# A change to a kernel

A Trainium2 kernel in raw Bass. Each change is traced through the code before it is run; then its result is given, and at the end why.

## The inputs

From the reference program:

~~~python
D_MODEL = 1024
BATCH = 1
SEQ = 1024
DEPTH = 1
DEC_BATCH = 8
DEC_SEQ = 1
PAST_LEN = 2048
PAGE_SIZE = 128
HEAD_DIM = 64
MIX_WIDTH = D_MODEL
N_HEADS_A = MIX_WIDTH // 2 // HEAD_DIM
N_HEADS_B = MIX_WIDTH // 2 // HEAD_DIM
N_KV_B = N_HEADS_B // 4
GQA_GROUP = N_HEADS_B // N_KV_B
A_PATTERNS = ((128, 1), (512, 4), (2048, 16))
A_WINDOW_MAX = 2048
B_WINDOW = 128
BLK = 128
D_FF = 2816
NUM_BUCKETS = 32
MAX_DISTANCE = 2048
N_HEADS_TOTAL = N_HEADS_A + N_HEADS_B
ALPHA = (2 * DEPTH) ** 0.25
BETA = (8 * DEPTH) ** -0.25
LN_EPS = 1e-5
NEG = -1e30
SCALE = HEAD_DIM ** -0.5
PROJ_COLS = 3 * N_HEADS_A * HEAD_DIM + N_HEADS_B * HEAD_DIM + 2 * N_KV_B * HEAD_DIM
kernel_name = "hymba_dilated_swa_sink_macaron_deepnorm_step"
~~~

The reference program's inputs, by name, type and shape:

~~~text
x_prompt: float32 [1, 1024, 1024]
x_sample: float32 [8, 1, 1024]
cache_a_k: float32 [1, 8, 2048, 8, 64]
cache_a_v: float32 [1, 8, 2048, 8, 64]
cache_b_k: float32 [1, 8, 128, 2, 64]
cache_b_v: float32 [1, 8, 128, 2, 64]
c_prompt: float32 [1, 1024]
c_sample: float32 [8, 1024]
rel_bias: float32 [32, 16]
w_ada: float32 [1, 1024, 9216]
b_ada: float32 [1, 9216]
ffn1_wg: float32 [1, 1024, 2816]
ffn1_wu: float32 [1, 1024, 2816]
ffn1_wd: float32 [1, 2816, 1024]
w_in: float32 [1, 1024, 2304]
w_out: float32 [1, 1024, 1024]
sinks: float32 [1, 8]
ffn2_wg: float32 [1, 1024, 2816]
ffn2_wu: float32 [1, 1024, 2816]
ffn2_wd: float32 [1, 2816, 1024]
ln_g: float32 [1, 3, 1024]
ln_b: float32 [1, 3, 1024]
~~~

## The kernel

This version passes the check below. Parts that the changes do not touch are left out, as marked.

~~~python
import math
from contextlib import ExitStack
import numpy as np
import concourse.bass as bass
from concourse import mybir
P = 128
D = 1024
KT = D // P
TP = 1024
NS = 8
T = TP + NS
TB = TP // P
NG = 3
TG = T // NG
# ... lines 15 to 17 left out
CH = FT // 2
# ... lines 19 to 25 stand in the diff
ALPHA = 2.0 ** 0.25
# ... lines 27 to 37 left out
    def at(self, name, shape, dtype, offset):
        size = 4 * int(np.prod(shape[1:]))
        assert offset % 32 == 0 and self.base + offset + size <= self.nc.sbuf_usable_end, (name, offset, size)
        return self.nc.alloc_sbuf_tensor_at(name, shape, dtype, offset=self.base + offset)
def up32(n):
    return (n + 31) // 32 * 32
class Numbers:
    def __init__(self, steps):
        self.of = {s: n + 1 for n, s in enumerate(steps)}
        self.total = len(self.of)
    def __getitem__(self, step):
        return self.of[step]
# ... lines 50 to 63 left out
def constants():
    hot = np.zeros((33, 4, EXT), np.float32)
    for kind, step in enumerate(STEPS_OF):
# ... lines 67 to 73 left out
    for j in range(EXTA):
        dist = TP - 1 - j
        times = sum(0 <= dist <= P * step and dist % step == 0 for step in STEPS_OF[:3])
        if times:
            joint[t5_bucket(np.array(dist)), j] = 8.0
            joint[32, j] = 8.0 * math.log(times)
        else:
            joint[32, j] = 8.0 * NEG
    rows = np.arange(NS * NH)
    who = np.concatenate([rows[:, None] // NH == np.arange(NS), rows[:, None] % NH == np.arange(NH),
                          rows[:, None] % NH // 4 == np.arange(2)], 1).astype(np.float32)
    return {"const_hot": hot, "const_joint": joint, "const_who": who}
def build(nc, io):
    ctx = ExitStack()
    with ctx:
        arena = Arena(nc)
        def sem(name):
            return ctx.enter_context(nc.semaphore(name))
        def dram(name, shape):
            return nc.dram_tensor(name, shape, F32, kind="Internal").ap()
        off = 0
        Y = arena.at("Y", [P, KT, T], F32, off); off += 4 * KT * T
        HOFF = off
        Hhi = arena.at("Hhi", [P, KT, T], F32R, off); off += 4 * KT * T
        Hlo = arena.at("Hlo", [P, KT, T], F32R, off); off += 4 * KT * T
        WOFF = off
        Whi, Wlo = [], []
        wbytes = 4 * KT * P
# ... lines 102 to 107 left out
        RAW = []
        for i in range(3):
            RAW.append(arena.at(f"RAW{i}", [P, KT, P], F32, off)); off += wbytes
        ident = arena.at("ident", [P, P], F32, off); off += 4 * P
# ... lines 112 to 124 left out
        BIG = off
        projT = arena.at("projT", [P, PT, T], F32, BIG)
        PROJ_END = BIG + up32(4 * PT * T)
# ... lines 128 to 140 left out
        ADA = []
# ... lines 142 to 164 left out
        bank = [psum[:, i, :] for i in range(8)]
        MISC = 7
        def group(g):
            return slice(g * TG, (g + 1) * TG)
        def mm3(pe, out, whi, wlo, xhi, xlo, first, last):
            pe.matmul(out, whi, xhi, start=first, stop=False)
            pe.matmul(out, whi, xlo, start=False, stop=False)
            return pe.matmul(out, wlo, xhi, start=False, stop=last)
# ... lines 173 to 180 left out
        raw_in = [sem(f"raw_in{i}") for i in range(3)]
        out_stored = sem("out_stored")
# ... lines 183 to 203 left out
        W = {"ffn1": ffn[1].w, "proj": Stream("proj"), "wout": Stream("wout"), "ffn2": ffn[2].w}
# ... lines 205 to 213 left out
        proj_done, proj_evac = sem("proj_done"), sem("proj_evac")
# ... lines 215 to 217 left out
        ln_lo, ln_y, ln_small = (sem(x) for x in ("ln_lo", "ln_y", "ln_small"))
# ... lines 219 to 222 left out
            def at(self, g):
                return NG * self.i + g + 1
# ... lines 225 to 229 left out
        ln = {i: Norm(i) for i in (1, 2, 3)}
        MEAN_BANK, VAR_BANK = (0, 1, 2), (7, 6, 5)
        INPUT = {"ffn1": init, "proj": ln[1], "ffn2": ln[2]}
        block = ctx.enter_context(nc.Block())
# ... lines 234 to 239 left out
        def split_lo(pool, phase, slot, raw, q):
            pool.wait_ge(W[phase].hi, q + 1)
            pool.tensor_tensor(Wlo[slot][:, :, :], RAW[raw][:, :, :], Whi[slot][:, :, :].bitcast(F32),
                               ALU.subtract).then_inc(W[phase].ready, 1)
# ... lines 244 to 249 left out
        def ffn_fetch_chunk(sp, x, c, slots=range(6)):
# ... lines 251 to 423 left out
            def step(ins):
                prep_steps[0] += 1
                ins.then_inc(mod_prep, 1)
                dve.wait_ge(mod_prep, prep_steps[0])
# ... lines 428 to 477 left out
            def step(ins):
                small_steps[0] += 1
                ins.then_inc(ln_small, 1)
                dve.wait_ge(ln_small, small_steps[0])
# ... lines 482 to 585 left out
        def norm_pool(pool, n, split_after=None):
            for g in range(NG):
                for half in range(2):
                    ks = slice(4 * half, 4 * half + 4)
                    pool.wait_ge(ln_hi, n.half_at(g, half))
                    pool.tensor_tensor(Hlo[:, ks, group(g)], NT[g % 2][:, ks, :], Hhi[:, ks, group(g)].bitcast(F32),
                                       ALU.subtract).then_inc(ln_lo, 1)
                if split_after and g in split_after:
                    ffn_split_lo(pool, ffn[1], 0, split_after[g])
        win = io["w_in"][0].rearrange("(k p) n -> p k n", p=P)
        def pair_split_hi(act, phase, done, i, j):
# ... lines 597 to 632 stand in the diff
                sp.wait_ge(W["wout"].ready, 2 * i + j + 1)
                cols = bass.ds((2 * i + j) * P, P)
                sp.dma_start(RAW[j][:, 0:4, :], wout[0:4 * P, cols].rearrange("(k p) n -> p k n", p=P)).then_inc(raw_in[j], 16)
                for s in range(2):
                    rows = wout[(4 + 2 * s) * P:(6 + 2 * s) * P, cols].rearrange("(t p) n -> p t n", p=HD)
                    sp.dma_start(RAW[j][HD * s:HD * s + HD, 4:8, :], rows).then_inc(raw_in[j], 16)
        out_ready, out_pe, out_act = sem("out_ready"), sem("out_pe"), sem("out_act")
        out_slot = [sem(f"out_slot{i}") for i in range(4)]
        OUT_BANKS = ((3, 4), (0, 1))
# ... lines 642 to 666 left out
        VT = arena.at("VT", [P, TB, 10, HD], F32, o); o += 4 * TB * 10 * HD
        BIASA = arena.at("BIASA", [P, NH, TP], F32, o); o += 4 * NH * TP
        tail = o
# ... lines 670 to 674 left out
        U_NEG = arena.at("U_NEG", [P, 3, NH], F32, o); o += 96
# ... lines 676 to 681 left out
        PTB = [arena.at(f"PTB{i}", [P, 2, 2, 4, P], F32, WOFF + 8192 * i) for i in range(2)]
        PTA0 = arena.at("PTA0", [P, 2, 4, 512], F32, BIG + 4 * T * TVA)
# ... lines 684 to 694 stand in the diff
        s_done, s_read, exp_done = sem("s_done"), sem("s_read"), sem("exp_done")
        sink_sum, sink_exp, den_sum, rden_done, normed = (sem(x) for x in (
            "sink_sum", "sink_exp", "den_sum", "rden_done", "normed"))
        t_done, pv_done, o_evac_b, o_evac_a = sem("t_done"), sem("pv_done"), sem("o_evac_b"), sem("o_evac_a")
# ... lines 699 to 710 left out
            return [(e, list(range(4 * c, min(4 * c + 4, i + 1)))) for e in range(2) for c in range(steps(u))]
# ... lines 712 to 717 stand in the diff
            if u >= UNITS or st >= steps(u):
# ... lines 719 to 832 left out
        def turn_evac(eng, u, half):
            i = u % TB
            for n, (e, kbs) in enumerate(pieces(u)):
# ... lines 836 to 838 left out
                eng.wait_ge(t_done, p + 1)
                if is_b(u):
                    if u >= 2:
                        eng.wait_ge(pv_done, u - 1)
# ... lines 843 to 848 stand in the diff
                        eng.wait_ge(pv_done, TB)
                    if s and t == 0 and kbs[0] >= 4:
                        eng.wait_ge(s_read, 2 * STEP_AT[TB])
                    table = PTA0 if s == 0 else PTA1 if kbs[0] < 4 else PTA2
                    dst = table[:, e, 0:len(kbs), (i % 4) * P:(i % 4 + 1) * P]
                    src = bank[4 + p % 2][:, 0:len(kbs) * P].rearrange("p (k q) -> p k q", q=P)
                if p % 2:
                    eng.tensor_copy(dst, src).then_inc(t_evac[1], 1)
                else:
                    eng.activation(dst, src, ACT.Copy).then_inc(t_evac[0], 1)
        def values_pe(pe, u):
# ... lines 860 to 862 left out
            pe.wait_ge(t_evac[0], (PIECE_AT[u + 1] + 1) // 2)
# ... lines 864 to 872 stand in the diff
                    for e in range(2):
                        last = pe.matmul(out[HD * e:HD * e + HD, :], VT[:, i + 1 - nb + kb, NH + e, :],
                                         PTB[u % 2][:, kb, e, :, :].rearrange("p t q -> p (t q)"),
                                         start=(kb == 0), stop=(kb == nb - 1))
            else:
                t, s = u // TB - 1, i // 4
                for kb in range(4 * s + 4):
                    lo = max(0, kb - 4 * s) * P
# ... lines 881 to 885 left out
        def outs_act(act, u):
# ... lines 887 to 899 stand in the diff
                                      ACT.Copy)
            last.then_inc(mix_split_hi, 1)
        def attention_pe(pe):
            for u in range(2):
# ... lines 904 to 913 stand in the diff
                for st in range(2):
                    scores_dve(dve, u, st)
            recip_dve(dve, 0)
            for u in range(UNITS):
                scores_dve(dve, u + 2, 0)
                turn_evac(dve, u, 0)
                scores_dve(dve, u + 2, 1)
# ... lines 921 to 926 stand in the diff
                for e in range(2):
                    exp_act(act, u, e)
            for u in range(UNITS):
                for half in range(2):
                    turn_evac(act, u, half)
# ... lines 932 to 960 stand in the diff
                sp.dma_start(io["bk_prompt"][0, 0].rearrange("t h d -> t (h d)"), KST[3][:, 512:640]).then_inc(out_stored, 16)
# ... lines 962 to 980 stand in the diff
        SR = arena.at("SR", [ROWS, 4, P + 1], F32, o); o += up32(16 * (P + 1))
        SBIAS = arena.at("SBIAS", [ROWS, 4, P + 1], F32, o); o += up32(16 * (P + 1))
        SV1 = arena.at("SV1", [ROWS, 64], F32, o); o += 256
# ... lines 984 to 1000 stand in the diff
        samp_done, new_out, new_in = (sem(x) for x in ("samp_done", "new_out", "new_in"))
        q_spread, q_copied, prd_own = sem("q_spread"), sem("q_copied"), sem("prd_own")
        samp_in = [sem(f"samp_in{i}") for i in range(3)]
        sampv_in = [sem(f"sampv_in{i}") for i in range(3)]
        BY_DVE = (2, 5)
        samp_tables = sem("samp_tables")
        prd_done, red_done, sampv_done = sem("prd_done"), sem("red_done"), sem("sampv_done")
        def cache_rows(name, n, step):
            rows = io[name][0, n].rearrange("(p s) h d -> p s (h d)", s=step)
# ... lines 1010 to 1014 left out
        def keys_sp(sp, n):
            if n >= 3:
                sp.wait_ge(red_done, n - 2)
            samp_load(sp, "k", n, n % 3, samp_in[n % 3])
        def samp_values_sp(sp, n):
            if n < 3:
                sp.wait_ge(red_done, max(m for m in range(NS) if m % 3 == n) + 1)
            else:
# ... lines 1023 to 1035 stand in the diff
                                                     [[0, NS], [EXT, NH], [1, P + 1]])).then_inc(samp_tables, 16)
        def samp_new_sp(sp):
            sp.wait_ge(samp_dve, samp_at["new"])
            sp.dma_start(new_rows.rearrange("a (n h) -> n a h", h=NH), SNEWT[:, :, :]).then_inc(new_out, 16)
            sp.wait_ge(new_out, 16)
            for a in range(2):
                sp.dma_start(SV1[:, 14 + a:15 + a], bass.AP(new_rows.tensor, a * ROWS, [[1, ROWS], [1, 1]])).then_inc(new_in, 16)
        def samp_products(eng, n):
# ... lines 1044 to 1046 left out
            if n >= 2:
                eng.wait_ge(red_done, n - 1)
# ... lines 1049 to 1051 left out
            for g in range(2):
                last = eng.tensor_tensor(PRDB[n % 2][:, 4 * g:4 * g + 4, :],
                                         QB[n % 2][:, :].rearrange("p (t s d) -> p s t d", s=2, d=HD)[:, g],
# ... lines 1055 to 1062 stand in the diff
                samp_products(dve, n)
                dve.wait_ge(prd_own, BY_DVE.index(n) + 1)
            else:
                dve.wait_ge(prd_done, n + 1 - sum(m < n for m in BY_DVE))
            dve.tensor_reduce(sT[:, 0:3, n, :], SK[n % 3][:, 0:1536].rearrange("p (s h d) -> p s h d", s=3, h=NH),
# ... lines 1068 to 1145 stand in the diff
            step("newc", dve.tensor_tensor(SR[:, 3, P:], SBIAS[:, 3, P:], SV1[:, 15:16], ALU.add))
            step("max_a", dve.tensor_reduce(SV1[:, 0:1], SR[:, 0:3, :].rearrange("p s k -> p (s k)"), AXX, ALU.max))
            step("max_b", dve.tensor_reduce(SV1[:, 1:2], SR[:, 3, :], AXX, ALU.max))
# ... lines 1149 to 1154 stand in the diff
            step("p_a", dve.tensor_scalar(SR[:, 0:3, :], SR[:, 0:3, :], SV1[:, 6:7], None, ALU.mult))
# ... lines 1156 to 1185 stand in the diff
            act.activation(flat, flat, ACT.Exp, bias=SV1[:, 2:3], scale=SCALE, accum_out=SV1[:, 4:5])
            act.activation(SR[:, 3, :], SR[:, 3, :], ACT.Exp, bias=SV1[:, 3:4], scale=SCALE, accum_out=SV1[:, 5:6])
            act.activation(SV1[:, EXPSINK], SV1[:, SINK], ACT.Exp, bias=SV1[:, 3:4]).then_inc(samp_act, 1)
        def out_half(eng, b, half):
            rows = P if b < TB else NS
            dst = OUTT[b % 4] if b < TB else OUTS
            eng.wait_ge(out_pe, b + 1)
            if 4 <= b < TB:
                eng.wait_ge(out_slot[b % 4], 16 * (b // 4))
            src = bank[OUT_BANKS[b % 2][half]][0:rows, :]
# ... lines 1196 to 1202 left out
        def _(sp):
# ... lines 1204 to 1245 left out
                ada_fetch(sp, 15, 8 + half, half)
# ... lines 1247 to 1276 stand in the diff
                wout_fetch(sp, i)
# ... lines 1278 to 1280 left out
            for b in range(TB):
                sp.wait_ge(out_ready, b + 1)
                sp.dma_start(io["y_prompt"][0, b * P:(b + 1) * P, :], OUTT[b % 4][:, :]).then_inc(out_slot[b % 4], 16)
# ... lines 1284 to 1289 left out
        def _(pool):
# ... lines 1291 to 1308 left out
            ffn_pool(pool, ffn[1], CH - 1, False)
# ... lines 1310 to 1319 stand in the diff
            for g in range(NG):
# ... lines 1321 to 1338 left out
        def _(act):
# ... lines 1340 to 1348 left out
            act.activation(Y[:, :, TP:], bank[6][:, 0:KT * NS].rearrange("p (k n) -> p k n", n=NS),
                           ACT.Copy).then_inc(setup_act, 1)
# ... lines 1351 to 1356 left out
            act.wait_ge(ffn[1].up_done, 6 * CH + 6)
# ... lines 1358 to 1374 stand in the diff
            mix_hi(act, 0)
# ... lines 1376 to 1393 left out
        def _(dve):
# ... lines 1395 to 1431 left out
            norm_dve(dve, ln[1])
# ... lines 1433 to 1440 stand in the diff
            samples_in(dve)
# ... lines 1442 to 1458 left out
        def _(pe):
# ... lines 1460 to 1502 left out
            ffn_pe(pe, ffn[1], 9)
# ... lines 1504 to 1524 stand in the diff
            norm_pe(pe, ln[2])
# ... lines 1526 to 1529 left out
            for b in range(TB + 1):
                cols = slice(b * P, (b + 1) * P) if b < TB else slice(TP, T)
                rows = P if b < TB else NS
# ... lines 1533 to 1539 left out
def kernel(**inputs):
# ... lines 1541 to 1545 left out
    arrays, io = {}, {}
# ... lines 1547 to 1549 left out
        io[name] = nc.dram_tensor(f"in_{name}", a.shape, _mybir.dt.from_np(a.dtype), kind="ExternalInput").ap()
    for name, shape in OUTPUTS:
        io[name] = nc.dram_tensor(f"out_{name}", shape, _mybir.dt.float32, kind="ExternalOutput").ap()
# ... lines 1553 to 1555 left out
~~~

## The check

Each version is built for the chip and then run in the instruction-level simulator with its race detector on. The run must end, and the outputs must be finite and agree with the reference within bounds. A version can fail by a data race, a semaphore race, a deadlock, NaN or inf, wrong values, a read of memory that it has not written, or a refusal by the build. The simulator fills memory that was never written with NaN and refuses most reads of bytes that still belong to an earlier tile.

## Change 1, to the kernel above

~~~diff
--- before.py
+++ after.py
@@ -19,7 +19,7 @@
 HD = 64
 NH = 8
 PT = 18
-TQA, TKA, TVA, TQB, TKB, TVB = 0, 4, 8, 12, 16, 17
+TQA, TQB, TKA, TKB, TVA, TVB = 0, 4, 8, 12, 13, 17
 MODS = 9
 MT = MODS * KT
 NC1 = 1 + NS
@@ -597,36 +597,44 @@
             if done is not None:
                 act.wait_ge(done, NG * (2 * i + j) - NG)
             split_hi(act, phase, j, j, i)
+        def tile_pe(pe, phase, done, evac, i, j, h_numbers, h_sem):
+            pe.wait_ge(W[phase].ready, 2 * i + j + 3)
+            for g in range(NG):
+                pe.wait_ge(h_sem, h_numbers[g])
+                u = NG * j + g
+                pe.wait_ge(evac, 6 * i + u + 1)
+                for k in range(KT):
+                    last = mm3(pe, bank[u][:, 0:TG], Whi[j][:, k, :], Wlo[j][:, k, :],
+                               Hhi[:, k, group(g)], Hlo[:, k, group(g)], k == 0, k == KT - 1)
+                last.then_inc(done, 1)
         def pair_pe(pe, phase, done, evac, i, h_numbers, h_sem):
             for j in range(2):
-                pe.wait_ge(W[phase].ready, 2 * i + j + 3)
-                for g in range(NG):
-                    pe.wait_ge(h_sem, h_numbers[g])
-                    u = NG * j + g
-                    pe.wait_ge(evac, 6 * i + u + 1)
-                    for k in range(KT):
-                        last = mm3(pe, bank[u][:, 0:TG], Whi[j][:, k, :], Wlo[j][:, k, :],
-                                   Hhi[:, k, group(g)], Hlo[:, k, group(g)], k == 0, k == KT - 1)
-                    last.then_inc(done, 1)
-        def proj_fetch(sp, i):
-            for j in range(2):
-                sp.wait_ge(W["proj"].ready, 2 * i + j + 1)
-                for k in (0, 4):
-                    sp.dma_start(RAW[j][:, k:k + 4, :], win[:, k:k + 4, bass.ds((2 * i + j) * P, P)]).then_inc(raw_in[j], 16)
-        def query_b_fetch(sp, t):
-            q, raw = TQB + t, t % 2
+                tile_pe(pe, phase, done, evac, i, j, h_numbers, h_sem)
+        SOURCE = {TKB: 16, TVB: 17}
+        SOURCE.update({TQA + t: t for t in range(4)})
+        SOURCE.update({TKA + t: 4 + t for t in range(4)})
+        SOURCE.update({TVA + t: 8 + t for t in range(4)})
+        def tile_fetch(sp, q):
+            raw = q % 2
             sp.wait_ge(W["proj"].ready, q + 1)
-            for s in range(2):
-                col = TQB * P + (4 * s + t) * HD
-                sp.dma_start(RAW[raw][:, :, HD * s:HD * s + HD], win[:, :, col:col + HD]).then_inc(raw_in[raw], 16)
+            if TQB <= q < TQB + 4:
+                for s in range(2):
+                    col = 12 * P + (4 * s + q - TQB) * HD
+                    sp.dma_start(RAW[raw][:, :, HD * s:HD * s + HD], win[:, :, col:col + HD]).then_inc(raw_in[raw], 16)
+                return
+            for k in (0, 4):
+                sp.dma_start(RAW[raw][:, k:k + 4, :], win[:, k:k + 4, SOURCE[q] * P:SOURCE[q] * P + P]
+                             ).then_inc(raw_in[raw], 16)
+        def tile_act(act, i, j, more):
+            for g in range(NG):
+                act.wait_ge(proj_done, 6 * i + NG * j + g + 1)
+                act.activation(projT[:, bass.ds(2 * i + j, 1), group(g)], bank[NG * j + g][:, 0:TG],
+                               ACT.Copy).then_inc(proj_evac, 1)
+            if more:
+                pair_split_hi(act, "proj", proj_done, i + 1, j)
         def proj_act(act, i, more):
             for j in range(2):
-                for g in range(NG):
-                    act.wait_ge(proj_done, 6 * i + NG * j + g + 1)
-                    act.activation(projT[:, bass.ds(2 * i + j, 1), group(g)], bank[NG * j + g][:, 0:TG],
-                                   ACT.Copy).then_inc(proj_evac, 1)
-                if more:
-                    pair_split_hi(act, "proj", proj_done, i + 1, j)
+                tile_act(act, i, j, more)
         wout = io["w_out"][0]
         def wout_fetch(sp, i):
             for j in range(2):
@@ -684,11 +692,12 @@
         PTA1 = arena.at("PTA1", [P, 2, 4, 512], F32, WOFF)
         PTA2 = arena.at("PTA2", [P, 2, 4, 512], F32, BIG + 4 * T * TVB)
         KST = [arena.at(f"KST{i}", [P, 10 * HD], F32, PROJ_END + 2560 * i) for i in range(4)]
-        RS = arena.at("RS", [NS, PT * P], F32, WOFF)
         new_rows = dram("new_rows", (2, NS * NH))
+        y_rows = dram("y_rows", (P, KT * T))
+        y_saved, y_back = sem("y_saved"), sem("y_back")
         akp = io["ak_prompt"][0, 0].rearrange("t h d -> t (h d)")
         av_heads = io["av_prompt"][0, 0]
-        kv_turned, kv_evac = sem("kv_turned"), sem("kv_evac")
+        kv_turned, k_evac, v_evac = sem("kv_turned"), sem("k_evac"), sem("v_evac")
         k_stored = [sem(f"k_stored{i}") for i in range(4)]
         v_stored = sem("v_stored")
         bb_in, ba_in, nsink_set = sem("bb_in"), sem("ba_in"), sem("nsink_set")
@@ -712,6 +721,8 @@
         STEP_AT = [sum(steps(v) for v in range(u)) for u in range(UNITS + 1)]
         PIECE_AT = [sum(len(pieces(v)) for v in range(u)) for u in range(UNITS + 1)]
         GROUP_END = list(range(TB)) + [TB + TB * t + 4 * s + 3 for t in range(4) for s in range(2)]
+        def out_bank(w):
+            return 6 if w < TB else 6 + w % 2
         def slot(u, e):
             return SLOT[(2 * u + e) % 6]
         def scores_pe(pe, u, st):
@@ -843,6 +854,8 @@
                     dst, src = PTB[u % 2][:, kbs[0], e, :, :].rearrange("p t q -> p (t q)"), bank[4 + p % 2]
                 else:
                     t, s = u // TB - 1, i // 4
+                    if u == TB:
+                        eng.wait_ge(samp_done, 1)
                     if t:
                         eng.wait_ge(pv_done, TB + 2 * (t - 1) + s + 1)
                     elif s:
@@ -864,9 +877,11 @@
             pe.wait_ge(t_evac[1], PIECE_AT[u + 1] // 2)
             if w >= TB + 2:
                 pe.wait_ge(o_evac_a, w - TB - 1)
-            elif w >= 2:
-                pe.wait_ge(o_evac_b, w - 1)
-            out = bank[6 + w % 2]
+            elif w == TB + 1:
+                pe.wait_ge(samp_done, 1)
+            elif w:
+                pe.wait_ge(o_evac_b, w)
+            out = bank[out_bank(w)]
             if is_b(u):
                 nb = min(i, 1) + 1
                 for kb in range(nb):
@@ -887,13 +902,13 @@
             if u >= 0 and is_b(u):
                 act.wait_ge(pv_done, u + 1)
                 act.activation(projT[:, TQB:TQB + 4, u * P:(u + 1) * P],
-                               bank[6 + u % 2].rearrange("p (t q) -> p t q", q=P), ACT.Copy).then_inc(o_evac_b, 1)
+                               bank[out_bank(u)].rearrange("p (t q) -> p t q", q=P), ACT.Copy).then_inc(o_evac_b, 1)
         def outs_dve(dve, u):
             if u in GROUP_END and not is_b(u):
                 w = GROUP_END.index(u)
                 t, s = u // TB - 1, u % TB // 4
                 dve.wait_ge(pv_done, w + 1)
-                dve.tensor_copy(projT[:, TQA + t, s * 512:(s + 1) * 512], bank[6 + w % 2]).then_inc(o_evac_a, 1)
+                dve.tensor_copy(projT[:, TQA + t, s * 512:(s + 1) * 512], bank[out_bank(w)]).then_inc(o_evac_a, 1)
         def mix_hi(act, g):
             for half, tile in enumerate((TQA, TQB)):
                 last = act.activation(Hhi[:, 4 * half:4 * half + 4, group(g)], projT[:, tile:tile + 4, group(g)],
@@ -904,10 +919,16 @@
                 for st in range(2):
                     scores_pe(pe, u, st)
             for u in range(UNITS):
+                if u == 2:
+                    samp_rows_turn_pe(pe)
                 for half in range(2):
                     scores_pe(pe, u + 2, half)
                     turn_pe(pe, u, half)
+                    if u == 7 and half == 0:
+                        samp_out_pe(pe)
                 values_pe(pe, u - 1)
+                if 3 <= u < 6:
+                    samp_values_pe(pe, range(3 * u - 9, min(3 * u - 6, NS)))
             values_pe(pe, UNITS - 1)
         def attention_dve(dve):
             for u in range(2):
@@ -921,6 +942,8 @@
                 recip_dve(dve, u + 1)
                 turn_evac(dve, u, 1)
                 outs_dve(dve, u - 1)
+                if u in SAMPLE_STEPS:
+                    SAMPLE_STEPS[u](dve)
             outs_dve(dve, UNITS - 1)
         def attention_act(act):
             for u in range(2):
@@ -932,29 +955,36 @@
                 for e in range(2):
                     exp_act(act, u + 2, e)
                 outs_act(act, u - 1)
+                if u == 0:
+                    samp_act_run(act)
         def attention_pool(pool):
             for u in range(UNITS):
                 norm_unit_pool(pool, u)
         def kv_pe(pe, b):
-            if b:
-                pe.wait_ge(kv_evac, 2 * b)
+            if b == 1:
+                pe.wait_ge(samp_dve, samp_at["rows2"])
+            if b >= 2:
+                pe.wait_ge(k_evac, b - 1)
+                pe.wait_ge(v_evac, b - 1)
             for which, tiles in enumerate((list(range(TKA, TKA + 4)) + [TKB], list(range(TVA, TVA + 4)) + [TVB])):
                 for n, t in enumerate(tiles):
-                    last = pe.transpose(bank[2 * which + n // 4][:, (n % 4) * P:(n % 4 + 1) * P],
+                    last = pe.transpose(bank[4 * (b % 2) + 2 * which + n // 4][:, (n % 4) * P:(n % 4 + 1) * P],
                                         projT[:, t, b * P:(b + 1) * P], ident[:, :])
             last.then_inc(kv_turned, 1)
         def kv_act(act, b):
             act.wait_ge(kv_turned, b + 1)
             if b >= 4:
                 act.wait_ge(k_stored[b % 4], 16)
-            act.activation(KST[b % 4][:, 0:512], bank[0], ACT.Copy)
-            act.activation(KST[b % 4][:, 512:640], bank[1][:, 0:P], ACT.Copy).then_inc(kv_evac, 1)
+            act.activation(KST[b % 4][:, 0:512], bank[4 * (b % 2)], ACT.Copy)
+            act.activation(KST[b % 4][:, 512:640], bank[4 * (b % 2) + 1][:, 0:P], ACT.Copy).then_inc(k_evac, 1)
         def kv_dve(dve, b):
-            dve.wait_ge(kv_evac, 2 * b + 1)
-            dve.tensor_copy(VT[:, b, 0:NH, 0:HD], bank[2].rearrange("p (h a) -> p h a", a=HD))
-            dve.tensor_copy(VT[:, b, NH:, 0:HD], bank[3][:, 0:P].rearrange("p (h a) -> p h a", a=HD)).then_inc(kv_evac, 1)
+            dve.wait_ge(kv_turned, b + 1)
+            low, high = bank[4 * (b % 2) + 2], bank[4 * (b % 2) + 3]
+            dve.tensor_copy(VT[:, b, 0:NH, 0:HD], low.rearrange("p (h a) -> p h a", a=HD))
+            dve.tensor_copy(VT[:, b, NH:, 0:HD], high[:, 0:P].rearrange("p (h a) -> p h a", a=HD)).then_inc(v_evac, 1)
         def kv_sp(sp, b):
-            sp.wait_ge(kv_evac, 2 * b + 2)
+            sp.wait_ge(k_evac, b + 1)
+            sp.wait_ge(v_evac, b + 1)
             sp.dma_start(akp[b * P:(b + 1) * P, :], KST[b % 4][:, 0:512]).then_inc(k_stored[b % 4], 16)
             sp.dma_start(av_heads[b * P:(b + 1) * P, :, :], VT[:, b, 0:NH, 0:HD]).then_inc(v_stored, 16)
             if b == TB - 1:
@@ -962,19 +992,19 @@
                 sp.dma_start(io["bv_prompt"][0, 0], VT[:, b, NH:, 0:HD]).then_inc(out_stored, 16)
         def table_b_sp(sp):
             sp.wait_ge(bias_spread, 32)
+            sp.wait_ge(red_done, NS)
             sp.dma_start(BIASB[:, :, :], bass.AP(bias_rows.tensor, P - 1, [[NH * EXT - 1, P], [EXT, NH], [1, 2 * P]])).then_inc(bb_in, 16)
             sp.dma_start(sinkb[:, :], bass.AP(io["sinks"].tensor, 0, [[0, P], [1, NH]])).then_inc(bb_in, 16)
         def table_a_sp(sp):
             sp.dma_start(BIASA[:, :, :], bass.AP(joint_rows.tensor, P - 1, [[NH * EXTA - 1, P], [EXTA, NH], [1, TP]])).then_inc(ba_in, 16)
         KC = 3 * NH * HD + 2 * HD
-        SK = [arena.at("SK0", [P, KC], F32, WOFF + 4 * PT * P), arena.at("SK1", [P, KC], F32, WOFF + 4 * PT * P + 4 * KC),
-              arena.at("SK2", [P, KC], F32, tail)]
-        PRDB = [arena.at(f"PRDB{i}", [P, NH, HD], F32, tail + 4 * KC + 2048 * i) for i in range(2)]
-        assert tail + 4 * KC + 4096 + 2048 <= tail + 12 * TP + 512
-        o = WOFF + 4 * PT * P + 8 * KC
-        QA = [arena.at("QA0", [P, NH * HD], F32, o), arena.at("QA1", [P, NH * HD], F32, o + 4096)]
-        QB = [arena.at("QB0", [P, NH * HD], F32, o + 2048), arena.at("QB1", [P, NH * HD], F32, tail + 4 * KC + 4096)]
-        assert o + 6144 <= WOFF + 7 * wbytes
+        SK = [arena.at(f"SK{i}", [P, KC], F32, 4 * KC * i) for i in range(3)]
+        RS = arena.at("RS", [NS, PT * P], F32, 12 * KC)
+        assert 12 * KC + 4 * PT * P <= 4 * KT * T
+        PRDB = [arena.at(f"PRDB{i}", [P, NH, HD], F32, WOFF + 4 * wbytes + 2 * wbytes + 2048 * i) for i in range(2)]
+        o = PROJ_END + 10240
+        QA = [arena.at(f"QA{i}", [P, NH * HD], F32, o + 4096 * i) for i in range(2)]
+        QB = [arena.at(f"QB{i}", [P, NH * HD], F32, o + 4096 * i + 2048) for i in range(2)]
         ROWS = NS * NH
         sT = arena.at("sT", [P, 4, NS, NH], F32, SILUOFF)
         o = BIG + 4 * T * TVA
@@ -984,17 +1014,17 @@
         NEW = arena.at("NEW", [NS, 2, NH, HD], F32, o); o += 4 * 2 * NH * HD
         SNEWT = arena.at("SNEWT", [NS, 2, NH], F32, o); o += 4 * 2 * NH
         MA = arena.at("MA", [ROWS, NH, HD], F32, o); o += 4 * NH * HD
-        MB = arena.at("MB", [ROWS, NH, HD], F32, o); o += 4 * NH * HD
+        MB = arena.at("MB", [P, NH, HD], F32, o); o += 4 * NH * HD
         assert o <= BIG + 4 * T * (TVA + 4)
         o = PROJ_END
         PZ = arena.at("PZ", [P, NS, 4, ROWS], F32, o); o += 4 * NS * 4 * ROWS
         PN = arena.at("PN", [NS, 2, ROWS], F32, o); o += 8 * ROWS
         assert o <= PROJ_END + 10592
         o = BIG + 4 * T * TVB
-        OBG = arena.at("OBG", [ROWS, 2, HD], F32, o)
-        OBS = arena.at("OBS", [ROWS, HD], F32, o + 512)
+        OBG = arena.at("OBG", [P, 2, HD], F32, o)
+        OBS = arena.at("OBS", [P, HD], F32, o + 512)
         DN = arena.at("DN", [ROWS, 2, NS], F32, o + 768)
-        who = arena.at("who", [ROWS, NS + NH + 2], F32, o + 832)
+        who = arena.at("who", [P, NS + NH + 2], F32, o + 832)
         MAX_, NEGM, DEN, RDEN = (slice(2 * i, 2 * i + 2) for i in range(4))
         SINK, SINK8, EXPSINK = (slice(i, i + 1) for i in (11, 12, 13))
         samp_pe, samp_act, samp_dve = sem("samp_pe"), sem("samp_act"), sem("samp_dve")
@@ -1023,13 +1053,14 @@
                 sp.wait_ge(sampv_done, n - 2)
             samp_load(sp, "v", n, n % 3, sampv_in[n % 3])
         def samp_outs_sp(sp):
-            sp.wait_ge(samp_dve, samp_at["rows"])
+            sp.wait_ge(samp_dve, samp_at["rows2"])
             for name, t, w in (("ak_sample", TKA, 4), ("av_sample", TVA, 4), ("bk_sample", TKB, 1), ("bv_sample", TVB, 1)):
                 sp.dma_start(io[name][0].rearrange("n t h d -> (n t) (h d)"), RS[:, t * P:(t + w) * P]).then_inc(out_stored, 16)
         def samp_tables_sp(sp):
             sp.wait_ge(kv_turned, TB)
             sp.wait_ge(bias_out, 80)
-            sp.dma_start(who[:, :], io["const_who"]).then_inc(samp_tables, 16)
+            for h in (0, ROWS):
+                sp.dma_start(who[h:h + ROWS, :], io["const_who"]).then_inc(samp_tables, 16)
             sp.dma_start(SV1[:, SINK], bass.AP(io["sinks"].tensor, 0, [[0, NS], [1, NH], [1, 1]])).then_inc(samp_tables, 16)
             for k in range(4):
                 sp.dma_start(SBIAS[:, k, :], bass.AP(bias_heads.tensor, k * NH * EXT + P - 1,
@@ -1055,8 +1086,11 @@
                                          k[:, g:g + 1, :].to_broadcast([P, 4, HD]), ALU.mult)
             last.then_inc(prd_own if n in BY_DVE else prd_done, 1)
         def samp_prod_pool(pool):
-            for n in range(NS):
-                if n not in BY_DVE:
+            for q in range(8, PT + 1):
+                if q < PT:
+                    split_lo(pool, "proj", q % 2, q % 2, q)
+                n = q - 11
+                if 0 <= n < NS and n not in BY_DVE:
                     samp_products(pool, n)
         def samp_sum_dve(dve, n):
             if n in BY_DVE:
@@ -1068,78 +1102,98 @@
                               AXX, ALU.add)
             dve.tensor_reduce(sT[:, 3, n, :], PRDB[n % 2][:, :, :], AXX, ALU.add).then_inc(red_done, 1)
         def spread_pe(pe, n):
-            if n >= 2:
-                pe.wait_ge(q_copied, n - 1)
+            if n:
+                pe.wait_ge(q_copied, n)
+            else:
+                pe.wait_ge(samp_dve, samp_at["rows1"])
             one = ident[0:NS, n:n + 1].to_broadcast([NS, P])
-            pe.matmul(bank[4 + 2 * (n % 2)], one, RS[:, TQA * P:(TQA + 4) * P], start=True, stop=True)
-            pe.matmul(bank[5 + 2 * (n % 2)], one, RS[:, TQB * P:(TQB + 4) * P], start=True, stop=True).then_inc(q_spread, 1)
+            pe.matmul(bank[6], one, RS[:, TQA * P:(TQA + 4) * P], start=True, stop=True)
+            pe.matmul(bank[7], one, RS[:, TQB * P:(TQB + 4) * P], start=True, stop=True).then_inc(q_spread, 1)
         def spread_act(act, n):
             act.wait_ge(q_spread, n + 1)
             if n >= 2:
                 act.wait_ge(red_done, n - 1)
-            act.activation(QA[n % 2][:, :], bank[4 + 2 * (n % 2)], ACT.Copy)
-            act.activation(QB[n % 2][:, :], bank[5 + 2 * (n % 2)], ACT.Copy).then_inc(q_copied, 1)
-        def samp_rows_pe(pe):
-            for t in range(PT):
-                last = pe.transpose(bank[t // 4][0:NS, (t % 4) * P:(t % 4 + 1) * P], projT[:, t, TP:], ident[:, :])
+            act.activation(QA[n % 2][:, :], bank[6], ACT.Copy)
+            act.activation(QB[n % 2][:, :], bank[7], ACT.Copy).then_inc(q_copied, 1)
+        ROW_BANKS = {t: (6 + (t % 8) // 4 if t < 16 else 5, t % 4 * P) for t in range(PT)}
+        def samp_rows_pe(pe, tiles):
+            for t in tiles:
+                at, col = ROW_BANKS[t]
+                last = pe.transpose(bank[at][0:NS, col:col + P], projT[:, t, TP:], ident[:, :])
             last.then_inc(samp_pe, 1)
-        def samp_pe_run(pe):
+        def samp_scores_pe(pe):
             pe.wait_ge(red_done, NS)
             for s in range(4):
-                last = pe.transpose(bank[0][0:ROWS, s * P:(s + 1) * P], sT[:, s, :, :].rearrange("p n h -> p (n h)"), ident[:, :])
+                last = pe.transpose(bank[7][0:ROWS, s * P:(s + 1) * P], sT[:, s, :, :].rearrange("p n h -> p (n h)"), ident[:, :])
             last.then_inc(samp_pe, 1)
+        def samp_rows_turn_pe(pe):
             pe.wait_ge(samp_dve, samp_at["d"])
             for s in range(4):
-                pe.transpose(bank[1][:, s * ROWS:(s + 1) * ROWS], SR[:, s, 0:P], ident[0:ROWS, 0:ROWS])
+                pe.transpose(bank[7][:, s * ROWS:(s + 1) * ROWS], SR[:, s, 0:P], ident[0:ROWS, 0:ROWS])
             for a in range(2):
-                last = pe.transpose(bank[2][0:NS, a * ROWS:(a + 1) * ROWS], DN[:, a, :], ident[0:ROWS, 0:ROWS])
+                last = pe.transpose(bank[7][0:NS, (4 + a) * ROWS:(5 + a) * ROWS], DN[:, a, :], ident[0:ROWS, 0:ROWS])
             last.then_inc(samp_pe, 1)
-            pe.wait_ge(samp_dve, samp_at["pz"])
-            oa, ob = bank[3][0:ROWS, :], bank[4][0:ROWS, 0:2 * HD]
-            for n in range(NS):
+        def samp_values_pe(pe, samples):
+            if samples[0] == 0:
+                pe.wait_ge(samp_dve, samp_at["pz"])
+            oa, ob = bank[7][0:ROWS, :], bank[7][ROWS:, 0:2 * HD]
+            for n in samples:
                 slot = n % 3
                 pe.wait_ge(sampv_in[slot], 64 * (n // 3 + 1))
                 for s in range(3):
                     pe.matmul(oa, PZ[:, n, s, :], SK[slot][:, s * 512:(s + 1) * 512], start=(n == 0 and s == 0), stop=False)
                 pe.matmul(ob, PZ[:, n, 3, :], SK[slot][:, 1536:], start=(n == 0), stop=False).then_inc(sampv_done, 1)
-            pe.matmul(oa, PN[:, 0, :], RS[:, TVA * P:(TVA + 4) * P], start=False, stop=True)
-            pe.matmul(ob, PN[:, 1, :], RS[:, TVB * P:(TVB + 1) * P], start=False, stop=True).then_inc(samp_pe, 1)
+            if samples[-1] == NS - 1:
+                pe.matmul(oa, PN[:, 0, :], RS[:, TVA * P:(TVA + 4) * P], start=False, stop=True)
+                pe.matmul(ob, PN[:, 1, :], RS[:, TVB * P:(TVB + 1) * P], start=False, stop=True).then_inc(samp_pe, 1)
+        def samp_out_pe(pe):
             pe.wait_ge(samp_dve, samp_at["mb"])
             for t in range(KT):
-                src = (MA if t < 4 else MB)[:, 2 * (t % 4):2 * (t % 4) + 2, :].rearrange("p h d -> p (h d)")
-                last = pe.matmul(bank[5][:, t * NS:(t + 1) * NS], src, who[:, 0:NS], start=True, stop=True)
+                rows = slice(0, ROWS) if t < 4 else slice(ROWS, P)
+                src = (MA[:, :, :] if t < 4 else MB[rows, :, :])[:, 2 * (t % 4):2 * (t % 4) + 2, :].rearrange("p h d -> p (h d)")
+                last = pe.matmul(bank[7][:, t * NS:(t + 1) * NS], src, who[rows, 0:NS], start=True, stop=True)
             last.then_inc(samp_pe, 1)
-        samp_at = Numbers(["rows", "new_mul", "new", "pz0", "bias", "newc", "max_a", "max_b", "sink8", "max_bs", "negm",
+        samp_at = Numbers(["rows1", "rows2", "new_mul", "new", "pz0", "bias", "newc", "max_a", "max_b", "sink8", "max_bs", "negm",
                            "den", "rden", "p_a", "p_b", "pnew_a", "pnew_b", "d_a", "d", "pz", "ma", "obg", "obs", "mb",
                            "out"])
-        def samp_dve_run(dve):
+        def samp_step(dve, name, ins):
+            ins.then_inc(samp_dve, 1)
+            dve.wait_ge(samp_dve, samp_at[name])
+        def samp_keys_dve(dve):
+            dve.wait_ge(samp_pe, 1)
+            for k in range(2):
+                last = dve.tensor_copy(RS[:, k * 512:(k + 1) * 512], bank[6 + k][0:NS, :])
+            samp_step(dve, "rows1", last)
+            for n in range(NS):
+                samp_sum_dve(dve, n)
+            dve.wait_ge(samp_pe, 2)
+            for k in range(2):
+                dve.tensor_copy(RS[:, (2 + k) * 512:(3 + k) * 512], bank[6 + k][0:NS, :])
+            samp_step(dve, "rows2", dve.tensor_copy(RS[:, 4 * 512:], bank[5][0:NS, 0:2 * P]))
+            for b in range(TB):
+                kv_dve(dve, b)
+        def samp_new_dve(dve):
             def step(name, ins):
-                ins.then_inc(samp_dve, 1)
-                dve.wait_ge(samp_dve, samp_at[name])
-            dve.wait_ge(samp_pe, 1)
-            for k in range(5):
-                w = 512 if k < 4 else 256
-                last = dve.tensor_copy(RS[:, k * 512:k * 512 + w], bank[k][0:NS, 0:w])
-            step("rows", last)
-            for n in range(NS):
-                kv_dve(dve, n)
-                samp_sum_dve(dve, n)
+                samp_step(dve, name, ins)
             dve.wait_ge(kv_turned, TB)
             heads = RS[:, :].rearrange("p (h d) -> p h d", d=HD)
-            dve.tensor_tensor(NEW[:, 0, :, :], heads[:, 0:8, :], heads[:, 8:16, :], ALU.mult)
+            dve.tensor_tensor(NEW[:, 0, :, :], heads[:, 0:8, :], heads[:, 2 * TKA:2 * TKA + 8, :], ALU.mult)
             for g in range(2):
                 last = dve.tensor_tensor(NEW[:, 1, 4 * g:4 * g + 4, :],
-                                         heads[:, 24:32, :].rearrange("p (t s) d -> p s t d", s=2)[:, g],
-                                         heads[:, 32 + g:33 + g, :].to_broadcast([NS, 4, HD]), ALU.mult)
+                                         heads[:, 2 * TQB:2 * TQB + 8, :].rearrange("p (t s) d -> p s t d", s=2)[:, g],
+                                         heads[:, 2 * TKB + g:2 * TKB + g + 1, :].to_broadcast([NS, 4, HD]), ALU.mult)
             step("new_mul", last)
             step("new", dve.tensor_reduce(SNEWT[:, :, :], NEW[:, :, :, :], AXX, ALU.add))
             for b in range(4):
                 dve.wait_ge(k_stored[b], 32)
             dve.wait_ge(out_stored, 16 * 6)
             step("pz0", dve.memset(PZ[:, :, :, :], 0.0))
-            dve.wait_ge(samp_pe, 2)
-            dve.wait_ge(samp_tables, 16 * 6)
-            step("bias", dve.tensor_tensor(SR[:, :, 0:P], bank[0][0:ROWS, :].rearrange("p (s k) -> p s k", s=4),
+        def samp_max_dve(dve):
+            def step(name, ins):
+                samp_step(dve, name, ins)
+            dve.wait_ge(samp_pe, 3)
+            dve.wait_ge(samp_tables, 16 * 7)
+            step("bias", dve.tensor_tensor(SR[:, :, 0:P], bank[7][0:ROWS, :].rearrange("p (s k) -> p s k", s=4),
                                            SBIAS[:, :, 0:P], ALU.add))
             dve.wait_ge(new_in, 32)
             dve.tensor_tensor(SR[:, 0:3, P:], SBIAS[:, 0:3, P:], SV1[:, 14:15].unsqueeze(1).to_broadcast([ROWS, 3, 1]), ALU.add)
@@ -1149,6 +1203,9 @@
             step("sink8", dve.tensor_scalar(SV1[:, SINK8], SV1[:, SINK], 1.0 / SCALE, None, ALU.mult))
             step("max_bs", dve.tensor_tensor(SV1[:, 1:2], SV1[:, 1:2], SV1[:, SINK8], ALU.max))
             step("negm", dve.tensor_scalar(SV1[:, NEGM], SV1[:, MAX_], -SCALE, None, ALU.mult))
+        def samp_prob_dve(dve):
+            def step(name, ins):
+                samp_step(dve, name, ins)
             dve.wait_ge(samp_act, 1)
             step("den", dve.tensor_tensor(SV1[:, 5:6], SV1[:, 5:6], SV1[:, EXPSINK], ALU.add))
             step("rden", dve.reciprocal(SV1[:, RDEN], SV1[:, DEN]))
@@ -1156,30 +1213,36 @@
             step("p_b", dve.tensor_scalar(SR[:, 3, :], SR[:, 3, :], SV1[:, 7:8], None, ALU.mult))
             step("pnew_a", dve.tensor_reduce(SV1[:, 8:9], SR[:, 0:3, P], AXX, ALU.add))
             step("pnew_b", dve.tensor_copy(SV1[:, 9:10], SR[:, 3, P:]))
-            step("d_a", dve.tensor_scalar(DN[:, 0, :], who[:, 0:NS], SV1[:, 8:9], None, ALU.mult))
-            step("d", dve.tensor_scalar(DN[:, 1, :], who[:, 0:NS], SV1[:, 9:10], None, ALU.mult))
-            dve.wait_ge(samp_pe, 3)
+            step("d_a", dve.tensor_scalar(DN[:, 0, :], who[0:ROWS, 0:NS], SV1[:, 8:9], None, ALU.mult))
+            step("d", dve.tensor_scalar(DN[:, 1, :], who[0:ROWS, 0:NS], SV1[:, 9:10], None, ALU.mult))
+        def samp_spread_dve(dve):
+            dve.wait_ge(samp_pe, 4)
             pz = PZ[:, :, :, :]
             diag = bass.AP(pz.tensor, pz.offset, [list(pz.ap[0]), [4 * ROWS + NH, NS], [ROWS, 4], [1, NH]])
-            dve.tensor_copy(diag, bank[1][:, 0:4 * ROWS].rearrange("p (s n h) -> p n s h", s=4, h=NH))
-            step("pz", dve.tensor_copy(PN[:, :, :], bank[2][0:NS, 0:2 * ROWS].rearrange("p (a r) -> p a r", a=2)))
-            dve.wait_ge(samp_pe, 4)
-            own = who[:, NS:NS + NH].unsqueeze(2).to_broadcast([ROWS, NH, HD])
-            step("ma", dve.tensor_tensor(MA[:, :, :], bank[3][0:ROWS, :].rearrange("p (h d) -> p h d", d=HD), own, ALU.mult))
-            step("obg", dve.tensor_tensor(OBG[:, :, :], bank[4][0:ROWS, 0:2 * HD].rearrange("p (g d) -> p g d", g=2),
-                                          who[:, NS + NH:].unsqueeze(2).to_broadcast([ROWS, 2, HD]), ALU.mult))
-            step("obs", dve.tensor_tensor(OBS[:, :], OBG[:, 0, :], OBG[:, 1, :], ALU.add))
+            dve.tensor_copy(diag, bank[7][:, 0:4 * ROWS].rearrange("p (s n h) -> p n s h", s=4, h=NH))
+            samp_step(dve, "pz", dve.tensor_copy(PN[:, :, :], bank[7][0:NS, 4 * ROWS:6 * ROWS].rearrange("p (a r) -> p a r", a=2)))
+        def samp_pick_dve(dve):
+            def step(name, ins):
+                samp_step(dve, name, ins)
+            dve.wait_ge(samp_pe, 5)
+            own = who[0:ROWS, NS:NS + NH].unsqueeze(2).to_broadcast([ROWS, NH, HD])
+            step("ma", dve.tensor_tensor(MA[:, :, :], bank[7][0:ROWS, :].rearrange("p (h d) -> p h d", d=HD), own, ALU.mult))
+            step("obg", dve.tensor_tensor(OBG[ROWS:, :, :], bank[7][ROWS:, 0:2 * HD].rearrange("p (g d) -> p g d", g=2),
+                                          who[ROWS:, NS + NH:].unsqueeze(2).to_broadcast([ROWS, 2, HD]), ALU.mult))
+            step("obs", dve.tensor_tensor(OBS[ROWS:, :], OBG[ROWS:, 0, :], OBG[ROWS:, 1, :], ALU.add))
             for g in range(2):
-                last = dve.tensor_tensor(MB[:, :, :].rearrange("p (t s) d -> p s t d", s=2)[:, g],
-                                         OBS[:, :].unsqueeze(1).to_broadcast([ROWS, 4, HD]),
-                                         who[:, NS + 4 * g:NS + 4 * g + 4].unsqueeze(2).to_broadcast([ROWS, 4, HD]),
+                last = dve.tensor_tensor(MB[ROWS:, :, :].rearrange("p (t s) d -> p s t d", s=2)[:, g],
+                                         OBS[ROWS:, :].unsqueeze(1).to_broadcast([ROWS, 4, HD]),
+                                         who[ROWS:, NS + 4 * g:NS + 4 * g + 4].unsqueeze(2).to_broadcast([ROWS, 4, HD]),
                                          ALU.mult)
             step("mb", last)
-            dve.wait_ge(samp_pe, 5)
-            o5 = bank[5][:, 0:KT * NS].rearrange("p (t n) -> p t n", n=NS)
+        def samp_out_dve(dve):
+            dve.wait_ge(samp_pe, 6)
+            o5 = bank[7][:, 0:KT * NS].rearrange("p (t n) -> p t n", n=NS)
             dve.tensor_copy(projT[:, TQA:TQA + 4, TP:], o5[:, 0:4, :])
-            step("out", dve.tensor_copy(projT[:, TQB:TQB + 4, TP:], o5[:, 4:8, :]))
+            samp_step(dve, "out", dve.tensor_copy(projT[:, TQB:TQB + 4, TP:], o5[:, 4:8, :]))
             dve.sem_inc(samp_done, 1)
+        SAMPLE_STEPS = {0: samp_max_dve, 1: samp_prob_dve, 2: samp_spread_dve, 6: samp_pick_dve, 7: samp_out_dve}
         def samp_act_run(act):
             act.wait_ge(samp_dve, samp_at["negm"])
             flat = SR[:, 0:3, :].rearrange("p s k -> p (s k)")
@@ -1247,30 +1310,38 @@
             with sp.Fori(9, CH) as c:
                 ffn_fetch_chunk(sp, ffn[1], c)
             after_phase(sp, "proj")
-            with sp.Fori(0, TQB // 2) as i:
-                proj_fetch(sp, i)
-            for t in range(4):
-                query_b_fetch(sp, t)
-            proj_fetch(sp, PT // 2 - 1)
+            for q in range(6):
+                tile_fetch(sp, q)
+            sp.wait_ge(ln_y, ln[1].at(NG - 1))
+            sp.dma_start(y_rows, Y[:, :, :].rearrange("p k t -> p (k t)")).then_inc(y_saved, 16)
+            for q in range(6, 8):
+                tile_fetch(sp, q)
+            sp.wait_ge(y_saved, 16)
+            for n in range(3):
+                keys_sp(sp, n)
+            for q in range(8, 14):
+                tile_fetch(sp, q)
+            for n in range(3, NS):
+                keys_sp(sp, n)
+                if n + 11 < PT:
+                    tile_fetch(sp, n + 11)
             sp.wait_ge(proj_done, NG * PT)
             sp.wait_ge(W["proj"].ready, PIECES["proj"] + 2)
-            for n in range(3):
-                keys_sp(sp, n)
+            table_b_sp(sp)
             samp_outs_sp(sp)
             for b in range(TB):
                 kv_sp(sp, b)
-                if b + 3 < NS:
-                    keys_sp(sp, b + 3)
-            table_b_sp(sp)
+            for n in range(3):
+                samp_values_sp(sp, n)
             samp_tables_sp(sp)
-            samp_values_sp(sp, 2)
             samp_new_sp(sp)
-            samp_values_sp(sp, 0)
-            samp_values_sp(sp, 1)
             table_a_sp(sp)
             for n in range(3, NS):
                 samp_values_sp(sp, n)
             sp.wait_ge(v_stored, 16 * TB)
+            sp.wait_ge(samp_pe, 5)
+            sp.wait_ge(out_stored, 16 * 6)
+            sp.dma_start(Y[:, :, :].rearrange("p k t -> p (k t)"), y_rows).then_inc(y_back, 16)
             after_phase(sp, "wout")
             sp.wait_ge(t_done, PIECE_AT[UNITS])
             with sp.Fori(0, KT // 2) as i:
@@ -1310,10 +1381,9 @@
             for j in range(2):
                 split_lo(pool, "proj", j, j, j)
             norm_pool(pool, ln[1])
-            with pool.Fori(1, PT // 2) as i:
+            with pool.Fori(1, 4) as i:
                 for j in range(2):
                     split_lo(pool, "proj", j, j, 2 * i + j)
-            pool.wait_ge(proj_done, NG * PT)
             samp_prod_pool(pool)
             attention_pool(pool)
             split_lo(pool, "wout", 0, 0, 0)
@@ -1358,17 +1428,15 @@
             for j in range(2):
                 pair_split_hi(act, "proj", None, 0, j)
             norm_act(act, ln[1])
-            with act.Fori(0, PT // 2 - 1) as i:
+            with act.Fori(0, 3) as i:
                 proj_act(act, i, True)
-            proj_act(act, PT // 2 - 1, False)
             act.wait_ge(ln_y, ln[1].at(NG - 1))
-            for n in range(2):
-                spread_act(act, n)
+            for t in range(6, PT):
+                tile_act(act, t // 2, t % 2, t + 2 < PT)
+                if 9 <= t < 9 + NS:
+                    spread_act(act, t - 9)
             for b in range(TB):
                 kv_act(act, b)
-                if b + 2 < NS:
-                    spread_act(act, b + 2)
-            samp_act_run(act)
             attention_act(act)
             act.wait_ge(o_evac_a, TB)
             pair_split_hi(act, "wout", None, 0, 0)
@@ -1433,8 +1501,10 @@
             for g in range(NG):
                 norm_y(dve, ln[1], g)
             dve.wait_ge(ln_y, ln[1].at(NG - 1))
-            samp_dve_run(dve)
+            samp_keys_dve(dve)
+            samp_new_dve(dve)
             attention_dve(dve)
+            dve.wait_ge(y_back, 16)
             with dve.Fori(0, KT // 2) as i:
                 wout_dve(dve, i)
             dve.wait_ge(wout_evac, NG * KT + 6)
@@ -1504,21 +1574,22 @@
             ffn_pe(pe, ffn[1], CH - 1, norm=ln[1])
             norm_pe(pe, ln[1])
             lo = [ln[1].half_at(g, 1) for g in range(NG)]
-            with pe.Fori(0, PT // 2) as i:
+            with pe.Fori(0, 4) as i:
                 pair_pe(pe, "proj", proj_done, proj_evac, i, lo, ln_lo)
+            for t in range(8, PT):
+                tile_pe(pe, "proj", proj_done, proj_evac, t // 2, t % 2, lo, ln_lo)
+                if t == 8:
+                    samp_rows_pe(pe, range(8))
+                if 9 <= t < 9 + NS:
+                    spread_pe(pe, t - 9)
+            pe.wait_ge(q_copied, NS)
             pe.wait_ge(proj_evac, NG * PT + 6)
-            samp_rows_pe(pe)
-            pe.wait_ge(samp_dve, samp_at["rows"])
-            for n in range(2):
-                spread_pe(pe, n)
+            samp_rows_pe(pe, range(8, PT))
             for b in range(TB):
                 kv_pe(pe, b)
-                if b + 2 < NS:
-                    spread_pe(pe, b + 2)
-            pe.wait_ge(kv_evac, 2 * TB)
-            pe.wait_ge(q_copied, NS)
-            samp_pe_run(pe)
-            pe.wait_ge(samp_done, 1)
+            pe.wait_ge(k_evac, TB)
+            pe.wait_ge(v_evac, TB)
+            samp_scores_pe(pe)
             attention_pe(pe)
             with pe.Fori(0, KT // 2) as i:
                 pair_pe(pe, "wout", wout_done, wout_evac, i, MIX_READY, mix_split)
~~~

### Trace

**Step 1. Hunks in order.**
- The tile order becomes TQA 0, TQB 4, TKA 8, TKB 12, TVA 13, TVB 17.
- `tile_pe`, `tile_fetch` and `tile_act` replace the pair loops, with a SOURCE column map.
- RS and SK0..2 move into Y, with `y_rows`, `y_saved` and `y_back`. `kv_evac` splits into `k_evac` and `v_evac`.
- `out_bank` uses bank 6 for w < 8. `samp_done` waits are added in `turn_evac` and `values_pe`.
- `attention_pe`, `attention_dve` and `attention_act` gain sample pieces, those on PE writing bank 7.
- `kv_pe` alternates banks 0-3 and 4-7. `table_b_sp` waits for `red_done`.
- PRDB, QA and QB move. MB, OBG, OBS and `who` are widened to P partitions.
- The Pool engine interleaves `split_lo` and products. `spread_pe` uses banks 6 and 7. `samp_rows_pe` takes a tile list, and the sample DVE code is cut into steps.
- The SP, Pool, ACT, DVE and PE main programs are re-ordered to match.

**Step 2. Does the new tile order fetch the right columns?** SOURCE gives TKA+t → 4+t, TVA+t → 8+t, TKB → 16, TVB → 17. Query-B tiles 4..7 use `col = 12 * P + (4 * s + q - TQB) * HD`, the old formula with t = q - 4. All 18 tiles are covered, each with two DMAs. DVE uses `heads[:, 2 * TKA:...]` and `2 * TKB + g`, so the head indices follow.

**Step 3. Space in Y.** KC = 3·512 + 128 = 1664. Three SK take 12·1664 = 19968 bytes and RS 9216, together 29184, against 4·8·1032 = 33024. It fits. The SP queue waits `ln[1].at(2)` = 6, stores Y, waits `y_saved` 16, then loads keys. RS is written only after tile 8, whose fetch SP issues after `y_saved`; the chain raw_in, hi, ready, PE, `samp_pe` orders that write.

**Step 4. Can the interleaved fetches deadlock?** `tile_fetch(q)` waits ready q+1, met by the split of q-2, because split q leaves the count at q+3. Keys 3 wait `red_done` 1. That needs products 0 at Pool q = 11, and tiles through 13 are already issued. Keys 5 wait `red_done` 3, which DVE supplies for n = 2. Keys 7 wait `red_done` 5, needing Pool q = 15, with tile 17 already fetched at n = 6. On ACT, `spread_act(2)` at t = 11 waits `red_done` 1 after hi of tile 13 is done. No cycle appears.

**Step 5. What does PE wait for before it reads projT at t = 8?** The new lines are:
`tile_pe(pe, "proj", proj_done, proj_evac, t // 2, t % 2, lo, ln_lo)`
`if t == 8: samp_rows_pe(pe, range(8))`
and inside, `pe.transpose(bank[at][0:NS, col:col + P], projT[:, t, TP:], ident[:, :])` for t = 0..7. `samp_rows_pe` contains no wait.

The evac wait in `tile_pe` is `6 * i + u + 1`. At i = 0 it asks for 1..6 before any matmul, so six increments come first; the final wait `NG * PT + 6` = 60 agrees. Tile t, group g is therefore evacuated at count 6 + 3t + g + 1.
- Tile 6: counts 25, 26, 27.
- Tile 7: counts 28, 29, 30.

PE tile 8 (i = 4, j = 0) waits 25, 26, 27: tile 6 only, since it reuses banks 0..2. Columns TP: are 1024..1031, in group 2 (688..1031). For tile 7 they are written at count 30. PE has waited for 27.

**Step 6. Does another wait close the gap?** Tile 8 also waits ready 11, the split of q = 8. That needs ACT's hi for q = 8, issued by `pair_split_hi(act, "proj", proj_done, i + 1, j)` inside `tile_act` for t = 6, before `tile_act` for t = 7. Through that chain PE knows of the evacuation of tile 6, not of tile 7. The `ln_lo` waits concern the norm. The transposes follow tile 8's matmuls on the PE queue, but that does not order them against ACT on its own queue; the Trainium skill's overview says engines run in parallel and synchronise only through semaphores. So ACT's write of `projT[:, 7, 688:1032]` and PE's read of `projT[:, 7, 1024:1032]` are unordered. In most timings ACT would finish while PE runs the 72 matmuls of tile 8, so values may well be right, yet nothing makes it so. The read is at fault on the happens-before graph.

**Step 7. Later samples on PE.** The second row group waits `q_copied` 8 and `proj_evac` 60 first, so it is ordered. It writes banks 6, 7 and 5; `kv_pe` at b = 1 uses banks 4-7 and waits `rows2`. At b ≥ 2 both `k_evac` and `v_evac` b-1 cover the banks of b-2.

**Step 8. Bank 7 inside attention.** Scores transposed to bank 7 wait `red_done` 8, after `k_evac` and `v_evac` reach 8. DVE reads them at u = 0. PE turns rows at u = 2 after "d" (DVE u = 1), then sums samples 0-2, 3-5, 6-7 at u = 3, 4, 5 after "pz". DVE picks at u = 6 with `samp_pe` 5, and PE writes outputs at u = 7 after "mb". The two accumulations occupy partitions 0-63 and 64-127, different quadrants, so their start flags do not clear each other under the PSUM page's zero-region rule. `out_bank` sends w < 8 to bank 6, and w = 9 waits `samp_done`. This closes.

**Step 9. Restoring Y and reused tables.** The reload waits `samp_pe` 5 and `out_stored` 96 (six stores), so SK and RS are dead, and DVE waits `y_back` before `wout_dve`. PTA0 covers the SR area from u = 8, behind `samp_done` on both engines. The left-out lines fixing other attention buffers and the norm's scratch cannot be checked here.

**Step 10. Weighing.** The one certain fault is the missing wait for the evacuation of tile 7 before the eight early transposes: PE has 27, the bytes need 30. It is met during projection, before every sample step. Actual timing may hide wrong values, but a race detector working from semaphores should report it. The forecast is a data race on projT.

Verdict before the run: it fails with a data race (chance of passing: 7 in 100).

### Result

The version failed with a data race.

~~~text
RaceCondition: Single-core race (core 0)
READ(projT_70) without proper synchronization with prior op WRITE(projT_70) which is Activation instruction #267, but this READ is only synchronized with Activation instructions through #264.
Prior Instruction I-1640 : ACT Activation wait:S[proj_done]>=24 out=[dt.float32@projT_70_set+7912:[[18576, 128], [1, 344]]] in=[dt.float32@psum_set+2560:[[4096, 128], [1, 344]], 0, 1, 0] func=ActivationFunctionType.Copy  update:S[proj_evac]++1
Current Instruction I-8896 :  PE Matmult out=[dt.float32@psum_set+3968:[[4096, 8], [1, 128]]] in=[dt.float32@ident_59_set:[[128, 128], [1, 128]], dt.float32@projT_70_set+8248:[[18576, 128], [1, 8]]] start_tensor_calc=True stop_tensor_calc=True is_transpose=True tile_size=(128, 32) tile_position=(0, 0)  update:S[samp_pe]++1
~~~

## Trying a fix

Steps 5 and 6 found this fault. Activation #267, with `proj_done` >= 24, is the copy of tile 7, group 2, into `projT_70`; the racing PE transpose reads that tile's eight sample columns, synchronized only through #264. A repair can supply `proj_evac` 30 before `samp_rows_pe(pe, range(8))`.

~~~diff
--- before.py
+++ after.py
@@ -1580,4 +1580,5 @@
                 tile_pe(pe, "proj", proj_done, proj_evac, t // 2, t % 2, lo, ln_lo)
                 if t == 8:
+                    pe.wait_ge(proj_evac, NG * 8 + 6)
                     samp_rows_pe(pe, range(8))
                 if 9 <= t < 9 + NS:
~~~

Count 30 comes with tile 7's last copy, so all eight transposes follow their writes. ACT makes that copy needing only `proj_done` 24 and the split of q = 8, which tile 8 needed already, so no cycle arises. Later increments come from ACT in order and do not race with the wait. The second row group already waits for 60. The remaining risk is a second fault, hidden so far, in the moved buffers or the bank 7 schedule. Chance of passing: 79 in 100.

The patched version failed with a data race.

~~~text
PsumBankConflict: PSUM bank conflict (core 0): PE WRITE(psum) and the earlier PE WRITE(psum) both use PSUM bank 7, partitions 0-31, and nothing orders them: the earlier instruction is PE instruction #6721 and engine PE is only synchronized with PE instructions through #6703. PSUM collision: two Tensor Engine matmuls from different row tiles (stationary operands at SBUF partitions 0 and 64, tiling mode 64x128) write the same PSUM bank quadrant (partitions 0-127 and 0-127) without ordering. The PE array runs different row tiles of one tiling mode concurrently; on trn2 this is NRT error 1004 (PSUM_COLLISION) at 4 or more fp32 columns per matmul and silently wrong sums at 1-2 columns. Order the two with a semaphore wait, or put them on different banks. (neuron-cc's scheduler fences such pairs, in a pass concourse does not run; Tile serializes the accesses to each PSUM bank.)
[cut]
~~~

### A second try, on top of the first

The first fault is gone; another that it hid now shows. The message, cut after its first paragraph, names two PE writes to bank 7: #6721 is the earlier one, and PE is synchronized with PE only through #6703. Stationary operands at partitions 0 and 64 point to `samp_out_pe`. The change put MB on `rows = slice(ROWS, P)`, while MA stays at 0, and both halves write `bank[7][:, t * NS:(t + 1) * NS]` with no wait between t = 3 and t = 4. Disjoint columns do not help: the Trainium skill's PSUM page says different row tiles may not write one bank together. The repair can order the halves. A wait suits, since attention holds the other banks: t = 3 raises `samp_pe` to 6, PE waits for it, and DVE's final count becomes 7.

~~~diff
--- before.py
+++ after.py
@@ -1150,4 +1150,7 @@
             pe.wait_ge(samp_dve, samp_at["mb"])
             for t in range(KT):
+                if t == 4:
+                    last.then_inc(samp_pe, 1)
+                    pe.wait_ge(samp_pe, 6)
                 rows = slice(0, ROWS) if t < 4 else slice(ROWS, P)
                 src = (MA[:, :, :] if t < 4 else MB[rows, :, :])[:, 2 * (t % 4):2 * (t % 4) + 2, :].rearrange("p h d -> p (h d)")
@@ -1238,5 +1241,5 @@
             step("mb", last)
         def samp_out_dve(dve):
-            dve.wait_ge(samp_pe, 6)
+            dve.wait_ge(samp_pe, 7)
             o5 = bank[7][:, 0:KT * NS].rearrange("p (t n) -> p t n", n=NS)
             dve.tensor_copy(projT[:, TQA:TQA + 4, TP:], o5[:, 0:4, :])
~~~

The increment sits on the t = 3 matmul, so the MB half starts only after the MA half has landed. Counts 1 to 5 keep their meaning, the halves give 6 and 7, and `samp_out_dve` reads bank 7 only after both. PE waits on its own earlier work, so no cycle arises. Other small-row matmuls on bank 7 start at partition 0. A third fault in later attention, the reload of Y or the numbers remains possible. Chance of passing: 80 in 100.

The patched version passed the check.

The pass confirms both patches as cures: count 30 is exactly tile 7's last evacuation, and the wait between t = 3 and t = 4 orders the two row tiles. Given up is any overlap of the transposes with that evacuation, and of the MA and MB matmuls. "Attention holds the other banks" rests partly on left-out lines for the score slots. Count 30 also rests on six first increments of `proj_evac` that stand in left-out lines; the wait for 60 agrees with them. The patched version was not run on a chip.

## Why change 1 failed

A read must be ordered after the write it consumes, and across engines in this kernel a semaphore wait gives that order. Before the change, `samp_rows_pe` ran once, after `proj_evac` reached `NG * PT + 6`.

The second rule is the PSUM page's: row tiles that share a bank need ordering. Before, MA and MB both started at partition 0, so there was one row tile.

On a chip the first order is equally missing, but tile 8's 72 matmuls likely give ACT time to finish, so harm is possible and unsettled (not run).

The trace in hindsight. The verdict before the run was right, by the real cause: step 5 decided it. Recounting 60, 11, 72 and 29184 confirms them.

Step 8's "This closes" is false. It compared the output partitions of the two accumulations, but not the partitions where the operands of `samp_out_pe` start. The second run reported that conflict, which the first race had hidden. Step 10's "The one certain fault" is false for the same reason: there were two. The PSUM page measures error 1004 from 4 columns up, and each of these matmuls writes 8.

Step 9 left some buffers to left-out lines; the patched version's pass settles that doubt as far as the check reaches.

To carry over. When a consumer is moved ahead of a phase's closing wait, recount the producer's semaphore for the last tile it reads; a wait that frees a reused PSUM bank may cover only an earlier tile. When an operand moves to another start partition, check for a second row tile writing the same bank.
